# A change to a kernel

A Trainium2 kernel in raw Bass. Each change is traced through the code before it is run; then its result is given, and at the end why.

## The inputs

From the reference program:

~~~python
D_MODEL = 1024
BATCH = 1
SEQ = 1024
DEPTH = 1
DEC_BATCH = 8
DEC_SEQ = 4
PAST_LEN = 512
PAGE_SIZE = 128
SSM_WIDTH = D_MODEL // 2
SSM_GROUP = 16
N_SSM_GROUPS = SSM_WIDTH // SSM_GROUP
SSM_STATE = 64
N_HEADS = 8
HEAD_DIM = 64
ATTN_WIDTH = N_HEADS * HEAD_DIM
N_IDX_HEADS = 8
IDX_DIM = 64
TOPK_MAX = 256
Q_BLOCK = 128
N_BUCKETS = 32
MAX_DISTANCE = 128
D_FF = 4 * D_MODEL
EPS = 1e-6
IN_SPLITS = (SSM_WIDTH, ATTN_WIDTH, ATTN_WIDTH, ATTN_WIDTH, N_IDX_HEADS * IDX_DIM, IDX_DIM, N_IDX_HEADS, D_MODEL, D_MODEL)
D_IN = SSM_WIDTH + 3 * ATTN_WIDTH + N_IDX_HEADS * IDX_DIM + IDX_DIM + N_IDX_HEADS + 2 * D_MODEL
kernel_name = 'hybrid_s5_dsa_gated_decode_step'
~~~

The reference program's inputs, by name, type and shape:

~~~text
x_prompt: float32 [1, 1024, 1024]
x_sample: float32 [8, 4, 1024]
cache_k: float32 [1, 40, 128, 8, 64]
cache_v: float32 [1, 40, 128, 8, 64]
cache_kidx: float32 [1, 40, 128, 64]
state_ssm_re: float32 [1, 8, 32, 64]
state_ssm_im: float32 [1, 8, 32, 64]
page_table: int32 [8, 4]
rel_bias: float32 [32, 8]
norm1_g: float32 [1, 1024]
w_in: float32 [1, 1024, 4680]
q_norm_g: float32 [1, 64]
k_norm_g: float32 [1, 64]
ssm_a_re: float32 [1, 32, 64]
ssm_a_im: float32 [1, 32, 64]
ssm_log_dt: float32 [1, 32]
ssm_b_re: float32 [1, 32, 64, 16]
ssm_b_im: float32 [1, 32, 64, 16]
ssm_c_re: float32 [1, 32, 16, 64]
ssm_c_im: float32 [1, 32, 16, 64]
ssm_d: float32 [1, 512]
w_glu: float32 [1, 512, 512]
w_ssm_out: float32 [1, 512, 1024]
w_attn_out: float32 [1, 512, 1024]
w_o: float32 [1, 1024, 1024]
norm2_g: float32 [1, 1024]
w_up: float32 [1, 1024, 4096]
w_down: float32 [1, 4096, 1024]
~~~

## The kernel

This version passes the check below. Parts that the changes do not touch are left out, as marked.

~~~python
import math
from contextlib import ExitStack
import numpy as np
import concourse.bass as bass
from concourse import mybir
P = 128
D = 1024
KD = D // P
SEQ = 1024
NB, NS = 8, 4
T = SEQ + NB * NS
NT = SEQ // P + 1
H, HD = 8, 64
# ... lines 14 to 16 left out
L = 8
NC = SEQ // L
UC = NC + 1 + 2 * NB
YC = NC + 1 + NB
SC = UC + 1
# ... lines 22 to 26 left out
TOPK, TOPKS = 256, LS // 4
NBUCK = 32
OFF_U, OFF_Q, OFF_K, OFF_V, OFF_QI, OFF_KI, OFF_G = 0, 512, 1024, 1536, 2048, 2560, 2632
TH = T // 3
NEG = 1e38
HIDE = 1e30
FIRST = TOPK // P
# ... lines 34 to 66 left out
def hybrid_kernel(nc, a, outs):
    (y_prompt, y_sample, nk_p, nv_p, nki_p, sre_p, sim_p, nk_s, nv_s, nki_s, sre_s, sim_s) = outs
    ctx = ExitStack()
    psum = ctx.enter_context(nc.psum_tensor("psum", [P, 8, 512], F32))
    def sem(name):
        return nc.alloc_semaphore(name=name)
# ... lines 73 to 81 left out
    def view(off, *dims):
        n = int(np.prod(dims))
        assert off + n <= WORDS
        views[0] += 1
        skip = off % 8
        x = nc.alloc_sbuf_tensor_at(f"view{views[0]}_at{off}", [P, skip + n], F32,
                                    offset=ARENA_AT + 4 * (off - skip))
        return shaped(x[:, skip:skip + n], dims)
# ... lines 90 to 100 left out
        return nc.dram_tensor(name, shape, F32, kind="Internal").ap()
# ... lines 102 to 108 left out
    def small(*dims):
        v = view(small_at[0], *dims)
        small_at[0] += int(np.prod(dims))
        assert small_at[0] <= 2200
        return v
    ident = small(P)
# ... lines 115 to 119 left out
    tri = small(P)
# ... lines 121 to 130 left out
    S = view(31896, 2, GP, SC)
# ... lines 132 to 184 left out
    VSETS = [(h, g0, min(3, GP - g0)) for g0 in range(0, GP, 3) for h in range(2)]
# ... lines 186 to 192 left out
    at = 0
# ... lines 194 to 198 left out
    def keys_of(i):
        return P * (i + 1) if i < NT - 1 else LS
# ... lines 201 to 229 left out
    UNITS = [(i, h) for i in range(FIRST, NT - 1) for h in range(H)]
    PAIRS = len(UNITS) // 2 + 1
# ... lines 232 to 247 left out
    with nc.Block() as block:
# ... lines 249 to 295 left out
        pT_done = sem("s2_pT")
# ... lines 297 to 581 left out
        def _(dve):
# ... lines 583 to 682 left out
            for k in range(1, 7):
                base = (phase[:, 0, k, :], phase[:, 1, k, :])
# ... lines 685 to 707 left out
            def wide(outr, outi, ar, ai, br, bi, t):
                link(v.tensor_tensor(outr, ar, br, ALU.mult))
                link(v.tensor_tensor(t, ai, bi, ALU.mult))
                link(v.tensor_tensor(outr, outr, t, ALU.subtract))
                link(v.tensor_tensor(outi, ar, bi, ALU.mult))
                link(v.tensor_tensor(t, ai, br, ALU.mult))
                link(v.tensor_tensor(outi, outi, t, ALU.add))
# ... lines 715 to 726 left out
            rs = NB * NS
# ... lines 728 to 763 left out
            for u, (i, h) in enumerate(UNITS):
# ... lines 765 to 767 left out
                nk_ = keys_of(i)
# ... lines 769 to 783 left out
        def _(pe):
            mm, tr = nc.tensor.matmul, nc.tensor.transpose
# ... lines 786 to 899 left out
            def prompt_units(p):
                i, h = UNITS[p]
                nk_ = keys_of(i)
# ... lines 903 to 905 left out
                for n0 in range(0, nk_, 512):
                    n1 = min(nk_, n0 + 512)
# ... lines 908 to 913 left out
            def pages_T(n):
# ... lines 915 to 920 left out
                last.then_inc(pT_done, 1)
# ... lines 922 to 984 left out
    Tb = view(36760, H, 2 * P)
    qT = view(39832, 4, T)
    kT = view(44056, 4, T)
# ... lines 988 to 996 left out
    cnt = small(NTK)
    kvec = small(NTK)
    need = small(NTK)
    allow = small(NTK)
    allow2 = small(NTK)
    nudge = small(NTK)
# ... lines 1003 to 1005 left out
    H4 = WC // HD
    msq = small(2, H4)
    tb_in = sem("tb_in")
    def mask_of(i):
        return masks[0:tw(i), sc_off[i]:sc_off[i] + keys_of(i)]
    def counting(i):
        return all_scores[0:tw(i), 0:keys_of(i)] if i >= WIDE else wide_masks[0:tw(i), 0:keys_of(i)]
    def rounds_by_v(n):
        return ALONE + max(0, (n - 1) // 2)
    def rounds_by_gate(j):
        if j < 6:
            return ALONE + 4 + (2 * j) // 3
# ... lines 1018 to 1023 stand in the diff
    QJ = [(which, c, i) for which in range(2) for c in range(2) for i in range(NT)]
    LJ = [(m, t3) for t3 in range(3) for m in range(4)]
    VA = 3
    S0 = VA
# ... lines 1028 to 1035 left out
    def k_stores(n, slot):
        return len([m for m in range(2 * NT, n) if m % 3 == slot])
    with nc.Block() as block:
# ... lines 1039 to 1051 left out
        gelu_done = sem("s3_gelu")
# ... lines 1053 to 1055 left out
        masked = sem("s3_masked")
# ... lines 1057 to 1062 left out
        bank_free = sem("s3_bank_free")
# ... lines 1064 to 1076 left out
        def _(sp):
# ... lines 1078 to 1114 left out
            for h in range(H):
                sp.dma_start(Tb[:, h, :], skew(h, P, 2 * P)).then_inc(tb_in, 16)
            sp.wait_ge(masked, 1)
# ... lines 1118 to 1136 left out
        def _(pool):
            tt = nc.gpsimd.tensor_tensor
            chain = [0]
            def link(ins):
                chain[0] += 1
                ins.then_inc(pool_chain, 1)
# ... lines 1143 to 1157 left out
            for k in range(7):
# ... lines 1159 to 1165 left out
                er, ei = (phase[:, r, k, :].unsqueeze(2).broadcast_to([P, GP, n]) for r in range(2))
                fr, fi = (turn[:, r, :, 1:lo] for r in range(2))
                t1, t2 = (x[:, 0:GP * n].rearrange("p (g c) -> p g c", c=n) for x in turn_t)
                link(tt(t1, fr, er, ALU.mult))
                link(tt(t2, fi, ei, ALU.mult))
                link(tt(turn[:, 0, :, lo + 1:2 * lo], t1, t2, ALU.subtract))
                link(tt(t1, fr, ei, ALU.mult))
                link(tt(t2, fi, er, ALU.mult))
                link(tt(turn[:, 1, :, lo + 1:2 * lo], t1, t2, ALU.add))
# ... lines 1175 to 1178 left out
            pool.memset(M, 0.0).then_inc(m_zero, 1)
            for n in range(13, len(CHUNKS)):
                split_low(pool, n)
            for z in range(2):
                pool.wait_ge(wg_hi_done, z + 1)
# ... lines 1184 to 1189 stand in the diff
            def count_until(r_end):
                while counted[0] < r_end:
                    act.wait_ge(thr_done, counted[0] + 1)
                    for i in ACT_TILES:
                        j = i - FIRST
                        nc.scalar.activation(mask_of(i), scores(i), ACT.Sign, bias=thr_f[:, j:j + 1], scale=-1.0,
                                             accum_out=cnt[:, j:j + 1]).then_inc(act_counted, 1)
# ... lines 1197 to 1205 left out
            for n, (half, g0, cnt_) in enumerate(VSETS):
                act.wait_ge(mm_done, S0 + n + 1)
                for r in range(2):
                    ins = nc.scalar.activation(S[64 * half:64 * half + 64, r, g0:g0 + cnt_, 1:SC],
                                               psum[64 * r:64 * r + 64, (S0 + n) % BANKS, 0:cnt_ * UC]
                                               .rearrange("p (g c) -> p g c", c=UC), ACT.Copy)
                ins.then_inc(out_done, 1)
            act.wait_ge(mm_done, I0 + 1)
            act.wait_ge(out_done, I0)
            for r in range(2):
                ins = nc.scalar.activation(S[:, r, :, NC + 1:NC + 1 + NB].rearrange("p g b -> p b g"),
                                           psum[:, I0 % BANKS, r * P:(r + 1) * P].rearrange("p (b g) -> p b g", g=GP), ACT.Copy)
            ins.then_inc(out_done, 1)
# ... lines 1219 to 1246 left out
            def evac_T(n):
                which, c, i = QJ[n]
                act.wait_ge(T_done, n + 1)
                nc.scalar.activation((qT, kT)[which][:, 2 * c:2 * c + 2, i * P:i * P + tw(i)],
                                     psum[:, 6 + n % 2, 0:2 * P].rearrange("p (m t) -> p m t", t=P)[:, :, 0:tw(i)],
                                     ACT.Copy, scale=1.0 if which else HD ** -0.5).then_inc(T_ev, 1)
            def high_y2(t):
                act.wait_ge(gelu_done, 8)
                nc.scalar.activation(y2_hi[t], y2[:, :, TH * t:TH * (t + 1)], ACT.Copy).then_inc(y2_hi_done, 1)
            for n, (which, c, i) in enumerate(QJ):
# ... lines 1257 to 1267 left out
                if n in (2 * NT, 2 * NT + 6):
                    for mm_ in range(n // (2 * NT + 6) * 2, n // (2 * NT + 6) * 2 + 2):
                        act.wait_ge(yt_in[mm_], 16)
                        nc.scalar.activation(y2[:, mm_, 0:SEQ].rearrange("p (c t) -> p t c", t=L), Yt[:, mm_, :, 0:NC],
                                             ACT.Gelu_apprx_tanh).then_inc(gelu_done, 1)
                        nc.scalar.activation(y2[:, mm_, SEQ:T].rearrange("p (b t) -> p t b", t=NS), Yt[:, mm_, 0:NS, NC + 1:YC],
                                             ACT.Gelu_apprx_tanh).then_inc(gelu_done, 1)
                if n in (3 * NT + 1, 3 * NT + 3):
                    z = (n - 3 * NT) // 3
                    act.wait_ge(wglu_in, 16)
                    act.wait_ge(gelu_done, 8)
# ... lines 1279 to 1294 left out
        def _(pe):
            mm, tr = nc.tensor.matmul, nc.tensor.transpose
            def bank_of(n):
                if n >= BANKS:
# ... lines 1299 to 1301 left out
                    elif p_ < L0:
                        pe.wait_ge(bank_free, p_ - Q0 + 1)
# ... lines 1304 to 1352 left out
            for s_ in range(0, len(VSETS), 2):
                _, g0, cnt_ = VSETS[s_]
                outs = [bank_of(Y0 + s_ + z) for z in range(2)]
                for q in range(cnt_):
# ... lines 1357 to 1359 left out
                    for r in range(2):
                        for z in range(2):
                            rs = slice(64 * z, 64 * z + 64)
# ... lines 1363 to 1390 left out
        def _(dve):
            v = nc.vector
            chain = [0]
            def link(ins):
                chain[0] += 1
                ins.then_inc(dve_chain, 1)
# ... lines 1397 to 1410 left out
            def count(op, of):
                for j, i in enumerate(tiles):
                    if i in of:
                        ins = v.tensor_scalar(mask_of(i), scores(i), thr_f[0:tw(i), j:j + 1], None, op, ALU.add,
                                              accum_out=cnt[0:tw(i), j:j + 1])
# ... lines 1416 to 1430 left out
            def sums(z):
                for to, of in ((tb, ta), (td, tc)):
                    for g in range(GP // 2):
                        n = GP // 2 * z + g
                        ins = v.tensor_tensor_scan(to[:, g, :], r8_p[:, n:n + 1].broadcast_to([P, NC]), of[:, g, :], 0.0,
                                                   ALU.mult, ALU.add)
                link(ins)
            def out_real(z):
                sr, _, cr, ci = frame(z)
# ... lines 1440 to 1442 left out
            def out_imaginary(z):
                _, si, cr, ci = frame(z)
# ... lines 1445 to 1492 left out
            v.memset(mark, 0.0).then_inc(masked, 1)
            def stat(n):
                r = own(QJ[n][2])
                ms = msq[r, n % 2, :]
                dve.wait_ge(sq_done, n + 1)
                if n >= 2:
                    dve.wait_ge(bank_free, n - 1)
                link(v.tensor_reduce(ms, sqb[r, n % 2, :].rearrange("p (h d) -> p h d", d=HD), AX.X, ALU.add))
                link(v.tensor_scalar(ms, ms, 1.0 / HD, EPS, ALU.mult, ALU.add))
                v.reciprocal(ms, ms).then_inc(mean_done, 1)
            def apply(n):
# ... lines 1504 to 1512 left out
                v.tensor_tensor(out, psum[r, (Q0 + n) % BANKS, 0:WC].rearrange("p (h d) -> p h d", d=HD),
                                msq[r, n % 2, :].unsqueeze(2).broadcast_to([w, H4, HD]), ALU.mult).then_inc(bank_free, 1)
                dve.wait_ge(bank_free, n + 1)
                g = (qg, kg)[which]
                v.tensor_tensor(out, out, g[r, :].unsqueeze(1).broadcast_to([w, H4, HD]), ALU.mult).then_inc(nrm_done, 1)
# ... lines 1518 to 1522 left out
            dve.wait_ge(gelu_done, 8)
# ... lines 1524 to 1526 left out
            for j, (m, t3) in enumerate(LJ):
                dve.wait_ge(sig_done, j + 1)
                cols = slice(TH * t3, TH * (t3 + 1))
                v.tensor_tensor(ys_raw[:, m, cols], y2[:, m, cols], sgl[:, j % 2, :], ALU.mult).then_inc(glu_done, 1)
    spent = [tb_in, mm_done, out_done, m_zero, m_in, uy_in, st_loaded, pool_chain, turned, scanned, *v_st, *g_st, *ys_st,
             *yt_in, gelu_done, state_T, so_done, so_st, masked, thr_done, act_counted, dve_chain, sq_done, mean_done,
             root_done, bank_free, nrm_done, T_done, T_ev, *k_st, wglu_in, wg_hi_done, wg_lo_done, y2_hi_done, y2_lo0_done, y2_lo_done,
             sig_done, glu_done]
    ya_raw = view(10648, 4, T)
# ... lines 1536 to 1542 stand in the diff
    Kp = [view(19096, NPG, AW), view(6424, NPG, AW), view(8472, NPG, AW), qT[:, :, 0:AW], view(27544, NPG, AW),
          view(21144, NPG, AW), view(19096, NPG, AW), qT[:, :, 0:AW]]
    Vp = [view(23192, NPG, AW), view(14872, NPG, AW), view(16920, NPG, AW), view(25240, NPG, AW), view(29592, NPG, AW),
# ... lines 1546 to 1590 stand in the diff
        sp.dma_start(dst, a[name].rearrange("l n r h d -> (l n) r (h d)")[bass.ds(page, 1)]
                     .rearrange("n r e -> (n r) e")).then_inc(done, 16)
    def load_new_v(sp, b):
        sp.dma_start(vnew[b % 5][0:NS, :], nv[1][NS * b:NS * (b + 1), :]).then_inc(v_in[b], 16)
    page_ids = {}
    def read_pages(sp, b):
        for j in range(NPG):
            page_ids[b, j] = page_of(sp, b, j)
    def load_keys(sp, b):
        for j in range(NPG):
            load_page(sp, Kp[b][:, j, :], "cache_k", page_ids[b, j], k_in[b])
# ... lines 1602 to 1621 stand in the diff
        pv_done = sem("s6_pv")
# ... lines 1623 to 1631 stand in the diff
                sp.dma_start(vsb[:, 4 * part:4 * part + 4], nv[0].rearrange("(j p) e -> p j e", p=P)
                             [:, 4 * part:4 * part + 4]).then_inc(done, 16)
            for b in range(4):
                for h in range(H):
                    r0 = H * NS * b + NS * h
                    sp.dma_start(TbS[r0:r0 + NS, :], skew(h, NS, P + NS)).then_inc(rest_in, 16)
            for b in range(2):
                load_new_v(sp, b)
# ... lines 1640 to 1656 stand in the diff
            pool.wait_ge(pool_done, 1)
            for m in range(4):
                for half in range(2):
                    rs, h = slice(64 * half, 64 * half + 64), 2 * m + half
# ... lines 1661 to 1894 stand in the diff
    TURNS = (0, 1, 5)
    k_smp = view(38920, 4, NB * NS)
    PTb = view(39048, NPG + 1, P)
    o_sb = view(36264, AW)
    Ps = view(49564, NG, LS)
    srs = small(NG)
    nmaxS = small(NG)
# ... lines 1902 to 1907 left out
    def load_wb(eng, m):
        for r, name in enumerate(("w_ssm_out", "w_attn_out")):
            eng.dma_start(wb[m % 2][:, r], a[name].rearrange("l (k p) e -> p (l k) e", p=P)
                          [:, :, m * P:(m + 1) * P]).then_inc(wb_in[m % 2], 16)
    def own_rows(y, g, half):
        cols = slice(SEQ + NS * BG * g, SEQ + NS * BG * (g + 1))
# ... lines 1914 to 1918 left out
    with nc.Block() as block:
# ... lines 1920 to 1923 left out
        qk_done = sem("s7_qk")
        bias_done = sem("s7_bias")
        max_done = sem("s7_max")
        exp_done = sem("s7_exp")
        recip_done = sem("s7_recip")
        pT_done = sem("s7_pT")
        pT_act = sem("s7_pT_act")
        pT_dve = sem("s7_pT_dve")
        pv_done = sem("s7_pv")
# ... lines 1933 to 1939 left out
        def _(sp):
# ... lines 1941 to 1956 left out
            sp.wait_ge(pv_done, 1)
# ... lines 1958 to 1961 left out
        def _(pe):
            mm, tr = nc.tensor.matmul, nc.tensor.transpose
# ... lines 1964 to 1972 left out
            def logits(g):
                if g:
                    pe.wait_ge(exp_done, g)
                for n0, n1 in ((0, 512), (512, LS)):
                    mm(psum[:, 2 + n0 // 512, 0:n1 - n0], eselb[0:HR, BG * g:BG * (g + 1)].rearrange("p b h t -> p (b h t)"),
                       mask_of(NT - 1)[:, n0:n1], start=True, stop=False)
                pe.wait_ge(kT_act, 2 * BG * (g + 1))
                pe.wait_ge(kT_dve, 2 * BG * (g + 1))
                for n0, n1 in ((0, 512), (512, LS)):
                    for m in range(4):
                        for b in range(BG):
                            last = mm(psum[HR * b:HR * (b + 1), 2 + n0 // 512, 0:n1 - n0], Qbd[:, BG * g + b, m, :],
                                      KTs[b][:, m, n0:n1], start=False, stop=(m == 3), tile_position=(0, HR * b))
                last.then_inc(qk_done, 1)
            def probs_T(g):
                pe.wait_ge(exp_done, g + 1)
# ... lines 1989 to 1993 left out
                tr(psum[0:NS, 3, P:2 * P], Ps[:, g, PAST:LS], ident).then_inc(pT_done, 1)
            def values(g):
                pe.wait_ge(pT_act, g + 1)
                pe.wait_ge(pT_dve, g + 1)
                if g:
                    pe.wait_ge(o_done, g)
                for b in range(BG):
                    pe.wait_ge(v_in[BG * g + b], 16 * (NPG + 1))
                for j in range(NPG):
                    for b in range(BG):
                        mm(psum[HR * b:HR * (b + 1), 7, :], PTb[:, j, HR * b:HR * (b + 1)], Vp[BG * g + b][:, j, :],
                           start=(j == 0), stop=False, tile_position=(0, HR * b))
                for b in range(BG):
                    last = mm(psum[HR * b:HR * (b + 1), 7, :], PTb[0:NS, NPG, HR * b:HR * (b + 1)],
                              vnew[(BG * g + b) % 5][0:NS, :], start=False, stop=True, tile_position=(0, HR * b))
                last.then_inc(pv_done, 1)
# ... lines 2010 to 2031 left out
        def _(dve):
            v = nc.vector
            def keys(b):
                for m in (1, 3):
                    n = 4 * b + m
                    dve.wait_ge(kT_done, n + 1)
                    if b >= BG and m == 1:
                        dve.wait_ge(qk_done, 1)
# ... lines 2040 to 2042 left out
            def row_max(g):
                dve.wait_ge(qk_done, g + 1)
                x = psum[:, 2:4, :].rearrange("p a b -> p (a b)")
                v.tensor_tensor(x[:, PAST - P:LS], x[:, PAST - P:LS], TbS, ALU.add).then_inc(bias_done, 1)
                dve.wait_ge(bias_done, g + 1)
                v.tensor_reduce(nmaxS[:, g:g + 1], x[:, 0:LS], AX.X, ALU.max, negate=True).then_inc(max_done, 1)
            def inverse(g):
                dve.wait_ge(exp_done, g + 1)
                v.reciprocal(srs[:, g:g + 1], srs[:, g:g + 1]).then_inc(recip_done, 1)
            def probs(g):
                dve.wait_ge(pT_done, g + 1)
                if g:
                    dve.wait_ge(pv_done, g)
                v.tensor_copy(PTb[0:NS, NPG, :], psum[0:NS, 3, P:2 * P]).then_inc(pT_dve, 1)
            def outputs(g):
                dve.wait_ge(pv_done, g + 1)
                dve.wait_ge(recip_done, g + 1)
# ... lines 2060 to 2062 left out
            def low(g):
                dve.wait_ge(hi_done, g + 1)
                for half in range(2):
                    ins = v.tensor_tensor(own_rows(yaT[1], g, half), diagonal(half), f32(own_rows(yaT[0], g, half)),
                                          ALU.subtract)
                ins.then_inc(lo_done, 1)
# ... lines 2069 to 2087 left out
        def _(act):
# ... lines 2089 to 2095 left out
            def exps(g):
                act.wait_ge(max_done, g + 1)
                nc.scalar.activation(Ps[:, g, :], psum[:, 2:4, :].rearrange("p a b -> p (a b)")[:, 0:LS], ACT.Exp,
                                     bias=nmaxS[:, g:g + 1], accum_out=srs[:, g:g + 1]).then_inc(exp_done, 1)
# ... lines 2100 to 2105 left out
            def high(g):
                act.wait_ge(oT_done, g + 1)
                for half in range(2):
                    ins = nc.scalar.activation(own_rows(yaT[0], g, half), diagonal(half), ACT.Copy)
# ... lines 2110 to 2132 left out
        def _(pool):
# ... lines 2134 to 2231 left out
    def mixing_vector(dve):
        v = nc.vector
        for n, (m, t3) in enumerate(MJ):
# ... lines 2235 to 2237 left out
            for r in range(2):
                if n >= 2:
                    dve.wait_ge(mix_done, n - 1)
                ins = v.tensor_tensor(prod[:, n % 2, r, :], psum[:, 2 * (n % 4) + r, 0:TH], gates[:, m % 2, r, cols],
# ... lines 2242 to 2247 left out
    TQ, TF = T // 4, T // 2
# ... lines 2249 to 2252 left out
    rs = view(46472, T)
# ... lines 2254 to 2257 left out
    XG = NT // 3 * P
# ... lines 2259 to 2262 left out
    PROD = {1: (A11, B11, X), 2: (A12, B21, X), 3: (S4, B22, W), 4: (A22, T4, Z),
# ... lines 2264 to 2277 left out
    UJ = list(EJ)
# ... lines 2279 to 2350 left out
    BLOCKS = ((CA[X], 0, 0), (CA[Z], 1, 0), (c22, 1, 1), (CA[W], 0, 1))
# ... lines 2352 to 2355 left out
        _, e, s = BLOCKS[b]
# ... lines 2357 to 2423 left out
        y_done = sem("s9_y")
# ... lines 2425 to 3324 left out
~~~

## The check

Each version is built for the chip and then run in the instruction-level simulator with its race detector on. The run must end, and the outputs must be finite and agree with the reference within bounds. A version can fail by a data race, a semaphore race, a deadlock, NaN or inf, wrong values, a read of memory that it has not written, or a refusal by the build. The simulator fills memory that was never written with NaN and refuses most reads of bytes that still belong to an earlier tile. The race detector takes semaphore waits and drains, with what follows from them, as order. Queue order serves between TensorE's matmuls and transposes, except in the row-tile case below; on another engine it does not order a compute instruction's write after an earlier compute instruction's read, whatever the distance. It also counts as data races, when nothing orders them, two engines on one PSUM bank and 32-partition quadrant, reads included; two matmuls from different row tiles of one tiling mode into one bank and quadrant; and two Pool instructions in which different Q7 cores both read or both write the same 16 partitions, the cores being counted from each operand's start partition. A wait on an engine's compute instruction covers its earlier compute instructions. Most reads of SBUF or PSUM bytes last written under another tensor's name are refused, padding included.

## Change 1, to the kernel above

~~~diff
--- before.py
+++ after.py
@@ -1018,6 +1018,42 @@
         if j < 27:
             return SCAN_AT + (j - 6) // 2
         return min(32, SCAN_AT + 10 + (4 * (j - 27)) // 5)
+    TILES = (3, 0, 1, 2, 4, 5, 6, 7)
+    STEPS = []
+    for i in TILES:
+        per = 4 if i < 2 else 2 if i < 4 else 1
+        STEPS += [(i, tuple(range(m, m + per))) for m in range(0, 4, per)]
+    ROWS = [(s, i, m, hh) for s, (i, ms) in enumerate(STEPS) for m in ms for hh in range(2)]
+    MASKED = [n for n, (_, i, _, _) in enumerate(ROWS) if i >= FIRST]
+    EARLY_MASKS = 4
+    head_mask = [view(o, SEQ) for o in (38808, 49564)]
+    max_done = sem("s6_max")
+    hmask_done = sem("s6_hmask")
+    far_done = sem("s6_far")
+    tri_done = sem("s6_tri")
+    def mask_place(n):
+        _, i, m, hh = ROWS[n]
+        return (hh, 512 * (m % 2) if i < 4 else 0, keys_of(i))
+    def head_mask_of(n):
+        hh, at, nk_ = mask_place(n)
+        return head_mask[hh][:, at:at + nk_]
+    def new_far(n):
+        _, i, m, _ = ROWS[n]
+        return m < (2 if i < 4 else 1)
+    def make_mask(pool, n):
+        _, i, m, hh = ROWS[n]
+        far = keys_of(i) - 2 * P
+        h0, a0, n0 = mask_place(n)
+        for x in MASKED[::-1]:
+            h1, a1, n1 = mask_place(x)
+            if x < n and h1 == h0 and a1 < a0 + n0 and a0 < a1 + n1:
+                pool.wait_ge(max_done, x + 1)
+                break
+        if new_far(n):
+            nc.gpsimd.tensor_copy(head_mask_of(n)[:, 0:far], mask_of(i)[:, 0:far]).then_inc(far_done, 1)
+            pool.wait_ge(far_done, len([x for x in MASKED if x <= n and new_far(x)]))
+        nc.gpsimd.tensor_tensor(head_mask_of(n)[:, far:far + 2 * P], mask_of(i)[:, far:far + 2 * P],
+                                Tb[:, 2 * m + hh, :], ALU.add).then_inc(hmask_done, 1)
     def skew(h, rows_, cols):
         return bass.AP(tensor=bias_dram.tensor, offset=h * P * 3 * P + P - 1, ap=[[3 * P - 1, rows_], [1, cols]])
     GJ = [(c, m, t3) for c in range(8) for m in range(2) for t3 in range(3)]
@@ -1184,6 +1220,14 @@
                 tt(wglu_lo[:, 2 * z:2 * z + 2], wglu[:, 2 * z:2 * z + 2], f32(wglu_hi[z]), ALU.subtract).then_inc(wg_lo_done, 1)
             pool.wait_ge(y2_hi_done, 1)
             tt(y2_lo[0], y2[:, :, 0:TH], f32(y2_hi[0]), ALU.subtract).then_inc(y2_lo0_done, 1)
+            pool.wait_ge(tb_in, 16 * H)
+            for h in range(H):
+                tt(Tb[:, h, P:2 * P], Tb[:, h, P:2 * P], tri, ALU.add).then_inc(tri_done, 1)
+            pool.wait_ge(tri_done, H)
+            pool.wait_ge(masked, 1)
+            pool.wait_ge(gelu_done, 8)
+            for n in MASKED[:EARLY_MASKS]:
+                make_mask(pool, n)
         @block.scalar
         def _(act):
             counted = [ALONE]
@@ -1536,7 +1580,7 @@
     yaT = (view_r("ya_hi", 14872, 4, T), view_r("ya_lo", 10648, 4, T))
     vsb = view(27544, NT - 1, AW)
     vnew = [view(31640 + AW * b, AW) for b in range(5)]
-    Pb = view(34712, 2, SEQ)
+    Pb = [view(o, 2 * SEQ) for o in (16920, 34712)]
     PTs = [view(o + 512 * n, 4, P) for o in (32664, 21144) for n in range(4)]
     inv_b = [view(o, H, HD) for o in (25240, 25752)]
     inv_T = [view(o, 4, P) for o in (26264, 26776)]
@@ -1546,45 +1590,68 @@
           qT[:, :, AW:2 * AW], view(21144, NPG, AW), view(27544, NPG, AW)]
     Qbd = view(48280, NB, 4, H * NS)
     TbS = view(49304, P + NS)
-    head_mask = [view(o, SEQ) for o in (38808, 49564)]
     eselb = view(49436, P).bitcast(BF16).rearrange("p (b h t) -> p b h t", h=H, t=NS)
     rsum = small(NT - 1, H)
-    nmax = small(2)
-    nmax2 = small(2, 2)
+    nmax = small(2, 8)
     k_in = [sem(f"k_in{q}") for q in range(NB)]
     v_in = [sem(f"v_in{q}") for q in range(NB)]
-    PAIRS = [(i, m) for i in range(NT - 1) for m in range(4)]
-    NPAIR = len(PAIRS)
-    WIDE_ROWS = 4
-    U_WIDE = 4 * WIDE_ROWS
+    NSTEP = len(STEPS)
     ON_ACT, ON_DVE = 0, 1
+    rows_of = [[n for n, row in enumerate(ROWS) if row[0] == s] for s in range(NSTEP)]
     groups = []
-    p_groups = []
+    step_groups = []
     inv_group = {}
-    for u, (i, m) in enumerate(PAIRS):
-        p_groups.append([])
-        for hh in range(2):
-            for b0 in range(0, i + 1, 4):
-                eng = hh if i < WIDE_ROWS else (ON_ACT if b0 else ON_DVE)
-                p_groups[u].append(len(groups))
-                groups.append((u, hh, b0, min(4, i + 1 - b0), eng))
-        if i and m == (1 if i < WIDE_ROWS else 0):
-            inv_group[i - 1] = len(groups)
-            groups.append((u, 0, -1, 4, ON_ACT))
-    inv_group[NT - 2] = len(groups)
-    groups.append((NPAIR, 0, -1, 4, ON_ACT))
+    for s, (i, ms) in enumerate(STEPS):
+        turns = [(n, b) for n in rows_of[s] for b in range(i + 1)]
+        quads = [turns[x:x + 4] for x in range(0, len(turns), 4)]
+        step_groups.append([])
+        for q, quad in enumerate(quads):
+            step_groups[s].append(len(groups))
+            groups.append((s, quad, ON_ACT if q < (len(quads) + 1) // 2 else ON_DVE))
+        if ms[-1] == 3:
+            inv_group[i] = len(groups)
+            groups.append((s, None, ON_ACT))
+    LATE = len(step_groups[0])
     def turn_bank(g):
-        return 4 + g % 2 if groups[g][0] < U_WIDE else 6
+        return g if g < LATE else 4 + (g - LATE) % 3
     def taken(g, eng):
-        return len([n for n in range(g + 1) if groups[n][4] == eng])
+        return len([n for n in range(g + 1) if groups[n][2] == eng])
     def slot(g):
-        return len([n for n in range(g) if groups[n][2] >= 0])
+        return len([n for n in range(g) if groups[n][1]])
     def in_slot(n):
-        return [g for g in range(len(groups)) if groups[g][2] >= 0][n]
-    def last_of(u, hh):
-        return [g for g in p_groups[u] if groups[g][1] == hh][-1]
-    def values_bank(i):
-        return 6 + i % 2 if i < WIDE_ROWS else 7
+        return [g for g in range(len(groups)) if groups[g][1]][n]
+    def place_of(n, b):
+        return [(g, groups[g][1].index((n, b))) for g in step_groups[ROWS[n][0]] if (n, b) in groups[g][1]][0]
+    def tile_ends(s):
+        return 0 <= s < NSTEP and STEPS[s][1][-1] == 3
+    def order_of(i):
+        return TILES.index(i)
+    def banks_of(n):
+        s, i, m, hh = ROWS[n]
+        ms = STEPS[s][1]
+        nk_ = keys_of(i)
+        base = 4 if s == 1 else 0
+        if nk_ > 512:
+            return base + 2 * hh, 0
+        per = 512 // nk_
+        each = (len(ms) + per - 1) // per
+        return base + each * hh + ms.index(m) // per, ms.index(m) % per * nk_
+    def held_banks(n):
+        b0 = banks_of(n)[0]
+        return set(range(b0, b0 + (keys_of(ROWS[n][1]) + 511) // 512))
+    def row_of(n):
+        nk_ = keys_of(ROWS[n][1])
+        b0, at = banks_of(n)
+        return psum[:, b0:b0 + (nk_ + 511) // 512, :].rearrange("p a b -> p (a b)")[:, at:at + nk_]
+    def p_of(n):
+        s, i, _, _ = ROWS[n]
+        nk_ = keys_of(i)
+        r = n - rows_of[s][0]
+        return Pb[s % 2][:, r * nk_:(r + 1) * nk_]
+    def nmax_of(n):
+        s = ROWS[n][0]
+        r = n - rows_of[s][0]
+        return nmax[:, s % 2, r:r + 1]
     def page_of(sp, b, j):
         return sp.value_load(pt[0:1, b * NPG + j:b * NPG + j + 1], min_val=0, max_val=n_phys - 1)
     def load_page(sp, dst, name, page, done):
@@ -1602,20 +1669,11 @@
     def load_values(sp, b):
         for j in range(NPG):
             load_page(sp, Vp[b][:, j, :], "cache_v", page_ids[b, j], v_in[b])
-    def row_bank(u, hh):
-        if u < U_WIDE:
-            return 2 * (u % 2) + hh
-        return 2 * ((2 * (u - U_WIDE) + hh) % 3)
-    def row_of(u, hh):
-        nk_ = keys_of(PAIRS[u][0])
-        b0 = row_bank(u, hh)
-        return psum[:, b0:b0 + (nk_ + 511) // 512, :].rearrange("p a b -> p (a b)")[:, 0:nk_]
     with nc.Block() as block:
         first_in = sem("s6_first_in")
         rest_in = sem("s6_rest_in")
         pool_done = sem("s6_pool")
         qk_done = sem("s6_qk")
-        max_done = sem("s6_max")
         exp_done = sem("s6_exp")
         pT_done = sem("s6_pT")
         out_of = [sem("s6_out_act"), sem("s6_out_dve")]
@@ -1623,9 +1681,6 @@
         recip_done = sem("s6_recip")
         inv_done = sem("s6_inv")
         y_done = sem("s6_y")
-        hmask_done = sem("s6_hmask")
-        far_done = sem("s6_far")
-        tri_done = sem("s6_tri")
         @block.sync
         def _(sp):
             for part, done in ((0, first_in), (1, rest_in)):
@@ -1640,17 +1695,19 @@
             for b in range(3):
                 read_pages(sp, b)
                 load_keys(sp, b)
-                load_values(sp, b)
+                if b < 2:
+                    load_values(sp, b)
             for b in range(3, NB):
                 read_pages(sp, b)
-            sp.wait_ge(qk_done, 2 * U_WIDE)
+            sp.wait_ge(qk_done, 2 * 4 * 4)
             load_keys(sp, 3)
+            sp.wait_ge(pT_done, step_groups[NSTEP - 2][-1] + 1)
+            load_values(sp, 2)
             sp.wait_ge(rest_in, 16 * (4 * H + 1))
         @block.gpsimd
         def _(pool):
-            pool.wait_ge(tb_in, 16 * H)
-            for h in range(H):
-                nc.gpsimd.tensor_tensor(Tb[:, h, P:2 * P], Tb[:, h, P:2 * P], tri, ALU.add).then_inc(tri_done, 1)
+            for n in MASKED[EARLY_MASKS:8]:
+                make_mask(pool, n)
             pool.memset(Qbd, 0.0).then_inc(pool_done, 1)
             pool.tensor_copy(eselb[0:NB * NS], hideb[0:NB * NS, 0:NB * NS].rearrange("p (b t) -> p b t", t=NS)
                              .unsqueeze(2).broadcast_to([NB * NS, NB, H, NS]))
@@ -1661,234 +1718,174 @@
                     pool.tensor_copy(Qbd[rs, :, m, NS * h:NS * (h + 1)],
                                      qT[rs, m, SEQ:T].rearrange("p (b t) -> p b t", t=NS)).then_inc(pool_done, 1)
             pool.wait_ge(pool_done, 9)
-            for u in range(4 * FIRST, NPAIR):
-                i, m = PAIRS[u]
-                far = keys_of(i) - 2 * P
-                for hh in range(2):
-                    if u > 4 * FIRST:
-                        pool.wait_ge(max_done, 2 * (u - 1) + hh + 1)
-                    if m == 0:
-                        pool.tensor_copy(head_mask[hh][:, 0:far], mask_of(i)[:, 0:far]).then_inc(far_done, 1)
-                        pool.wait_ge(far_done, 2 * (i - FIRST) + hh + 1)
-                    nc.gpsimd.tensor_tensor(head_mask[hh][:, far:far + 2 * P], mask_of(i)[:, far:far + 2 * P],
-                                            Tb[:, 2 * m + hh, :], ALU.add).then_inc(hmask_done, 1)
+            for n in MASKED[8:]:
+                make_mask(pool, n)
         @block.tensor
         def _(pe):
             mm, tr = nc.tensor.matmul, nc.tensor.transpose
-            def rows_free(u):
-                if u > U_WIDE:
-                    pe.wait_ge(exp_done, 2 * u - 1)
-                elif u == U_WIDE:
-                    pe.wait_ge(exp_done, 2 * u)
-                elif u >= 2:
-                    pe.wait_ge(exp_done, 2 * u - 2)
-                if u == U_WIDE + 1:
-                    for eng in (ON_ACT, ON_DVE):
-                        last_g = [g for g in p_groups[U_WIDE - 1] if groups[g][4] == eng][-1]
-                        pe.wait_ge(out_of[eng], taken(last_g, eng))
-            def products(u, n0, last_span):
-                i, m = PAIRS[u]
-                n1 = min(keys_of(i), n0 + 512)
-                for hh in range(2):
-                    rs = slice(64 * hh, 64 * hh + 64)
-                    ins = mm(psum[:, row_bank(u, hh) + n0 // 512, 0:n1 - n0], qT[rs, m, i * P:(i + 1) * P], kT[rs, m, n0:n1],
-                             start=True, stop=True)
-                    if last_span:
-                        ins.then_inc(qk_done, 1)
-            def logits(u):
-                i = PAIRS[u][0]
-                rows_free(u)
-                spans = list(range(0, keys_of(i), 512))[::-1]
-                for n0 in spans:
-                    products(u, n0, n0 == 0)
+            def row_free(n):
+                s = ROWS[n][0]
+                if s < 2:
+                    return
+                if s in (2, 3):
+                    for g in step_groups[0]:
+                        if turn_bank(g) in held_banks(n):
+                            pe.wait_ge(out_of[groups[g][2]], taken(g, groups[g][2]))
+                if s > 2:
+                    pe.wait_ge(max_done, 1 + max(x for x in range(rows_of[s][0]) if held_banks(x) & held_banks(n)))
+            def logits(s):
+                i, ms = STEPS[s]
+                nk_ = keys_of(i)
+                for k, m in enumerate(ms):
+                    for n0 in list(range(0, nk_, 512))[::-1]:
+                        n1 = min(nk_, n0 + 512)
+                        for hh in range(2):
+                            n = rows_of[s][2 * k + hh]
+                            row_free(n)
+                            rs = slice(64 * hh, 64 * hh + 64)
+                            ins = mm(row_of(n)[:, n0:n1], qT[rs, m, i * P:(i + 1) * P], kT[rs, m, n0:n1], start=True, stop=True)
+                            if n0 == 0:
+                                ins.then_inc(qk_done, 1)
             def bank_free(g):
-                before = g - 1 if turn_bank(g) == 6 else g - 2
-                if before >= 0 and turn_bank(before) == turn_bank(g):
-                    eng = groups[before][4]
-                    pe.wait_ge(out_of[eng], taken(before, eng))
-                elif turn_bank(g) == 6:
-                    pe.wait_ge(y_done, WIDE_ROWS - 1)
-            def turn_p(u, n):
-                g = p_groups[u][n]
-                _, hh, b0, cnt_, _ = groups[g]
-                pe.wait_ge(exp_done, 2 * u + hh + 1)
-                bank_free(g)
-                for b in range(cnt_):
-                    last = tr(psum[:, turn_bank(g), b * P:(b + 1) * P], Pb[:, hh, (b0 + b) * P:(b0 + b + 1) * P], ident)
-                last.then_inc(pT_done, 1)
-            def values(u, j0, j1):
-                i, m = PAIRS[u]
-                if j0 == 0:
-                    if u == 0:
-                        pe.wait_ge(first_in, 16)
-                    if (i, m) == (4, 0):
-                        pe.wait_ge(rest_in, 16 * (4 * H + 1))
-                    if m == 0 and i >= 2:
-                        pe.wait_ge(y_done, i - 1 if i < WIDE_ROWS else i)
-                    for eng in (ON_ACT, ON_DVE):
-                        last_g = [g for g in p_groups[u] if groups[g][4] == eng][-1]
-                        pe.wait_ge(out_of[eng], taken(last_g, eng))
-                for j in range(j0, j1):
-                    for hh in range(2):
-                        h = 2 * m + hh
-                        g = [g for g in p_groups[u] if groups[g][1] == hh][j // 4]
-                        last = mm(psum[64 * hh:64 * hh + 64, values_bank(i), m * P:(m + 1) * P],
-                                  vsb[:, j, h * HD:(h + 1) * HD], PTs[slot(g) % 8][:, j % 4, :],
-                                  start=(j == 0), stop=(j == i))
-                if j1 == i + 1:
-                    last.then_inc(pv_done, 1)
+                if turn_bank(g) >= 4 and g - 3 >= LATE:
+                    eng = groups[g - 3][2]
+                    pe.wait_ge(out_of[eng], taken(g - 3, eng))
+            def turn_p(s):
+                for g in step_groups[s]:
+                    quad = groups[g][1]
+                    bank_free(g)
+                    for x, (n, b) in enumerate(quad):
+                        pe.wait_ge(exp_done, n + 1)
+                        last = tr(psum[:, turn_bank(g), x * P:(x + 1) * P], p_of(n)[:, b * P:(b + 1) * P], ident)
+                    last.then_inc(pT_done, 1)
+            def values(s):
+                i, ms = STEPS[s]
+                if s == 0:
+                    pe.wait_ge(first_in, 16)
+                    pe.wait_ge(max_done, rows_of[1][-1] + 1)
+                if (i, ms[0]) == (4, 0):
+                    pe.wait_ge(rest_in, 16 * (4 * H + 1))
+                if ms[0] == 0 and s:
+                    pe.wait_ge(y_done, order_of(i))
+                for eng in (ON_ACT, ON_DVE):
+                    pe.wait_ge(out_of[eng], taken([g for g in step_groups[s] if groups[g][2] == eng][-1], eng))
+                for k, m in enumerate(ms):
+                    for j in range(i + 1):
+                        for hh in range(2):
+                            h = 2 * m + hh
+                            g, x = place_of(rows_of[s][2 * k + hh], j)
+                            last = mm(psum[64 * hh:64 * hh + 64, 7, m * P:(m + 1) * P], vsb[:, j, h * HD:(h + 1) * HD],
+                                      PTs[slot(g) % 8][:, x, :], start=(j == 0), stop=(j == i))
+                last.then_inc(pv_done, 1)
             def inverses(i):
                 g = inv_group[i]
                 bank_free(g)
-                pe.wait_ge(inv_done, i + 1)
-                x = inv_b[i % 2].rearrange("p h d -> p (h d)")
+                pe.wait_ge(inv_done, order_of(i) + 1)
+                x = inv_b[order_of(i) % 2].rearrange("p h d -> p (h d)")
                 for m in range(4):
                     last = tr(psum[:, turn_bank(g), m * P:(m + 1) * P], x[:, m * P:(m + 1) * P], ident)
                 last.then_inc(pT_done, 1)
-            def narrow(u):
-                i, m = PAIRS[u]
-                logits(u + 1)
-                turn_p(u, 0)
-                turn_p(u, 1)
-                if m == 1 and i:
-                    inverses(i - 1)
-                if u:
-                    values(u - 1, 0, PAIRS[u - 1][0] + 1)
-            def wide(u):
-                i, m = PAIRS[u]
-                blocks = PAIRS[u - 1][0] + 1
-                c1 = blocks // 2
-                c2 = blocks - 1 if m == 0 else blocks
-                if u + 1 < NPAIR:
-                    rows_free(u + 1)
-                    products(u + 1, 512, False)
-                turn_p(u, 0)
-                if u + 1 < NPAIR:
-                    products(u + 1, 0, True)
-                turn_p(u, 1)
-                values(u - 1, 0, c1)
-                turn_p(u, 2)
-                values(u - 1, c1, c2)
-                turn_p(u, 3)
-                if m == 0:
-                    values(u - 1, c2, blocks)
-                    inverses(i - 1)
             logits(0)
-            for u in range(U_WIDE):
-                narrow(u)
-            for u in range(U_WIDE, NPAIR):
-                wide(u)
-            inverses(NT - 2)
-            values(NPAIR - 1, 0, NT - 1)
+            logits(1)
+            turn_p(0)
+            for s in range(1, NSTEP):
+                if s + 1 < NSTEP:
+                    logits(s + 1)
+                values(s - 1)
+                turn_p(s)
+                if tile_ends(s):
+                    inverses(STEPS[s][0])
+            values(NSTEP - 1)
         @block.vector
         def _(dve):
             v = nc.vector
-            def row_max(u, hh):
-                i, m = PAIRS[u]
+            def row_max(n):
+                s, i, m, hh = ROWS[n]
                 nk_ = keys_of(i)
-                n = 2 * u + hh
-                nmax = nmax2[:, u % 2, hh:hh + 1]
                 dve.wait_ge(qk_done, n + 1)
-                x = row_of(u, hh)
-                if u >= 2:
-                    dve.wait_ge(exp_done, n - 3)
+                if s >= 2:
+                    dve.wait_ge(pT_done, step_groups[s - 2][-1] + 1)
                 if i < FIRST:
-                    dve.wait_ge(tri_done, min(H, 2 * m + hh + 1) if i == 0 else H)
+                    dve.wait_ge(tri_done, H)
                     added = Tb[:, 2 * m + hh, 2 * P - nk_:2 * P]
                 else:
-                    dve.wait_ge(hmask_done, n - 8 * FIRST + 1)
-                    added = head_mask[hh][:, 0:nk_]
-                v.tensor_tensor_reduce(out=x, in0=x, in1=added, scale=-1.0, scalar=3e38, op0=ALU.add,
-                                       op1=ALU.min, accum_out=nmax).then_inc(max_done, 1)
-            def evac(u, n):
-                g = p_groups[u][n]
+                    dve.wait_ge(hmask_done, MASKED.index(n) + 1)
+                    added = head_mask_of(n)
+                v.tensor_tensor_reduce(out=p_of(n), in0=row_of(n), in1=added, scale=-1.0, scalar=3e38, op0=ALU.add,
+                                       op1=ALU.min, accum_out=nmax_of(n)).then_inc(max_done, 1)
+            def evac(g):
                 dve.wait_ge(pT_done, g + 1)
                 if slot(g) >= 8:
                     dve.wait_ge(pv_done, groups[in_slot(slot(g) - 8)][0] + 1)
-                w = groups[g][3]
+                w = len(groups[g][1])
                 v.tensor_copy(PTs[slot(g) % 8][:, 0:w, :],
                               psum[:, turn_bank(g), 0:w * P].rearrange("p (b t) -> p b t", t=P)).then_inc(out_of[ON_DVE], 1)
             def invert(i):
-                dve.wait_ge(exp_done, H * (i + 1))
+                k = order_of(i)
+                dve.wait_ge(exp_done, max(n for n, row in enumerate(ROWS) if row[1] == i) + 1)
                 v.reciprocal(rsum[:, i, :], rsum[:, i, :]).then_inc(recip_done, 1)
-                dve.wait_ge(recip_done, i + 1)
-                if i >= 2:
-                    dve.wait_ge(pT_done, inv_group[i - 2] + 1)
-                v.tensor_copy(inv_b[i % 2], rsum[:, i, :].unsqueeze(2).broadcast_to([P, H, HD])).then_inc(inv_done, 1)
+                dve.wait_ge(recip_done, k + 1)
+                if k >= 2:
+                    dve.wait_ge(pT_done, inv_group[TILES[k - 2]] + 1)
+                v.tensor_copy(inv_b[k % 2], rsum[:, i, :].unsqueeze(2).broadcast_to([P, H, HD])).then_inc(inv_done, 1)
             def finish(i):
-                dve.wait_ge(pv_done, 4 * (i + 1))
+                dve.wait_ge(pv_done, max(s for s, step in enumerate(STEPS) if step[0] == i) + 1)
                 dve.wait_ge(out_of[ON_ACT], taken(inv_group[i], ON_ACT))
-                v.tensor_tensor(ya_raw[:, :, i * P:(i + 1) * P], psum[:, values_bank(i), :].rearrange("p (m t) -> p m t", t=P),
-                                inv_T[i % 2], ALU.mult).then_inc(y_done, 1)
-            dve.wait_ge(tb_in, 16 * H)
-            row_max(0, 0)
-            row_max(0, 1)
-            for u, (i, m) in enumerate(PAIRS[:U_WIDE]):
-                row_max(u + 1, 0)
-                row_max(u + 1, 1)
-                if m == 0 and i:
-                    invert(i - 1)
-                evac(u, 1)
-                if m == 2 and i:
-                    finish(i - 1)
-            invert(WIDE_ROWS - 1)
-            for u in range(U_WIDE, NPAIR):
-                i, m = PAIRS[u]
-                evac(u, 0)
-                if m == 1:
-                    finish(i - 1)
-                if u + 1 < NPAIR:
-                    row_max(u + 1, 0)
-                evac(u, 2)
-                if u + 1 < NPAIR:
-                    row_max(u + 1, 1)
-                if m == 3:
-                    invert(i)
-            finish(NT - 2)
+                v.tensor_tensor(ya_raw[:, :, i * P:(i + 1) * P], psum[:, 7, :].rearrange("p (m t) -> p m t", t=P),
+                                inv_T[order_of(i) % 2], ALU.mult).then_inc(y_done, 1)
+            for n in rows_of[0] + rows_of[1]:
+                row_max(n)
+            for s in range(NSTEP):
+                if s:
+                    ahead = rows_of[s + 1] if s + 1 < NSTEP else []
+                    for n in ahead[:1]:
+                        row_max(n)
+                    if tile_ends(s):
+                        invert(STEPS[s][0])
+                    for n in ahead[1:]:
+                        row_max(n)
+                    if tile_ends(s - 1):
+                        finish(STEPS[s - 1][0])
+                for g in step_groups[s]:
+                    if groups[g][2] == ON_DVE:
+                        evac(g)
+            finish(TILES[-1])
         @block.scalar
         def _(act):
-            def evac(u, n):
-                g = p_groups[u][n]
+            def evac(g):
                 act.wait_ge(pT_done, g + 1)
                 if slot(g) >= 8:
                     act.wait_ge(pv_done, groups[in_slot(slot(g) - 8)][0] + 1)
-                w = groups[g][3] * P
+                w = len(groups[g][1]) * P
                 nc.scalar.activation(PTs[slot(g) % 8].rearrange("p b t -> p (b t)")[:, 0:w], psum[:, turn_bank(g), 0:w],
                                      ACT.Copy).then_inc(out_of[ON_ACT], 1)
             def take_inverses(i):
                 g = inv_group[i]
+                k = order_of(i)
                 act.wait_ge(pT_done, g + 1)
-                if i >= 2:
-                    act.wait_ge(y_done, i - 1)
-                nc.scalar.activation(inv_T[i % 2].rearrange("p m t -> p (m t)"), psum[:, turn_bank(g), :],
+                if k >= 2:
+                    act.wait_ge(y_done, k - 1)
+                nc.scalar.activation(inv_T[k % 2].rearrange("p m t -> p (m t)"), psum[:, turn_bank(g), :],
                                      ACT.Copy).then_inc(out_of[ON_ACT], 1)
-            def exps(u, hh):
-                i, m = PAIRS[u]
-                act.wait_ge(max_done, 2 * u + hh + 1)
-                if u:
-                    act.wait_ge(pT_done, last_of(u - 1, hh) + 1)
-                nc.scalar.activation(Pb[:, hh, 0:keys_of(i)], row_of(u, hh), ACT.Exp, bias=nmax2[:, u % 2, hh:hh + 1],
-                                     scale=-1.0,
+            def exps(n):
+                _, i, m, hh = ROWS[n]
+                act.wait_ge(max_done, n + 1)
+                nc.scalar.activation(p_of(n), p_of(n), ACT.Exp, bias=nmax_of(n), scale=-1.0,
                                      accum_out=rsum[:, i, 2 * m + hh:2 * m + hh + 1]).then_inc(exp_done, 1)
-            exps(0, 0)
-            exps(0, 1)
-            for u, (i, m) in enumerate(PAIRS[:U_WIDE]):
-                evac(u, 0)
-                if m == 1 and i:
-                    take_inverses(i - 1)
-                exps(u + 1, 0)
-                exps(u + 1, 1)
-            for u in range(U_WIDE, NPAIR):
-                i, m = PAIRS[u]
-                if u > U_WIDE:
-                    exps(u, 1)
-                evac(u, 1)
-                if u + 1 < NPAIR:
-                    exps(u + 1, 0)
-                evac(u, 3)
-                if m == 0:
-                    take_inverses(i - 1)
-            take_inverses(NT - 2)
+            for n in rows_of[0]:
+                exps(n)
+            for s in range(NSTEP):
+                ahead = rows_of[s + 1] if s + 1 < NSTEP else []
+                early = len(ahead) // 2 if s else 0
+                for n in ahead[:early]:
+                    exps(n)
+                for g in step_groups[s]:
+                    if groups[g][2] == ON_ACT and groups[g][1]:
+                        evac(g)
+                for n in ahead[early:]:
+                    exps(n)
+                if tile_ends(s):
+                    take_inverses(STEPS[s][0])
     spent += [v8_st, *w_raw_in, w_hi_done, w_lo_done, uc_in, first_in, rest_in, pool_done, qk_done, max_done, exp_done, pT_done, *out_of, pv_done, recip_done,
               inv_done, y_done, hmask_done, far_done, tri_done]
     KTs = [view(o, 4, LS) for o in (34200, 36856, 46120, 44056)]
~~~

### Trace

1. The hunks in order.
   - Hunk 1: defines `TILES`, `STEPS`, `ROWS`, `MASKED` and `make_mask`. Moves `head_mask` (38808, 49564) and the semaphores `max_done`, `hmask_done`, `far_done`, `tri_done` ahead of the s3 block.
   - Hunk 2: the s3 Pool stream adds `tri` to `Tb` and makes the first four masks.
   - Hunk 3: `Pb` becomes two views of 2048 words, at 16920 and 34712.
   - Hunk 4: `nmax` is (2, 8); new groups, turn banks, row banks and `p_of`.
   - Hunks 5 and 6: `row_bank` and the local semaphores go.
   - Hunk 7: the sync stream delays `load_values(sp, 2)`.
   - Hunks 8 and 9: Pool, PE, DVE and ACT streams of s6 rewritten.

2. The tables. `STEPS` gives s0 = (3,(0,1)), s1 = (3,(2,3)), s2 = (0, four m), s3 = (1, four m), s4 and s5 = tile 2, and s6 to s21 one m each of tiles 4 to 7, so `NSTEP` = 22. `ROWS` has 64 entries: n0-3 in s0, n4-7 in s1, n8-15 in s2, n16-23 in s3, n24-31 in s4 and s5, then two per step. The order inside s0 is n0 = (m0, hh0), n1 = (m0, hh1), n2 = (m1, hh0), n3 = (m1, hh1). `FIRST` is 2, so `MASKED` is n0-7 and n24-63.

3. Early masks. For n0-3, `mask_place` gives (0,0), (1,0), (0,512), (1,512), each 512 wide. No two overlap, so no `max_done` wait is needed. `far` is 256; the copies raise `far_done` to 1, 2, 3, 4 and each is waited for. `Tb` is covered by `tb_in` at 128 and `tri_done` at 8; the masks by `masked`. Is anything of s3 still live at 38808 to 39832 or 49564 to 50588 when these are written? The other views of that block are left out, so only the wait `pool.wait_ge(gelu_done, 8)` shows the intent, and this place stays open.

4. Later masks. n4 = (m2, hh0) falls on (0,0) over n0 and waits `max_done` 1. n24 (tile 2, 384 wide at 0) overlaps n4 and waits `max_done` 5. DVE signals `max_done` in row order, because its calls are rows 0 to 7 and then each following step's rows ascending. Closed by `pool.wait_ge(max_done, x + 1)`.

5. Sync stream. `load_keys(sp, 3)` overwrites `qT` columns 0 to 511, tiles 0 to 3, which are rows n0-31. The wait `2 * 4 * 4` = 32 on `qk_done` covers them. `Vp[2]` at 16920 is `Pb[0]`'s memory; even steps use `Pb[0]`, and the last is step 20. The load waits for that step's last transpose by `step_groups[NSTEP - 2][-1] + 1`. Both close.

6. Row banks of s0, by `banks_of`. `nk_` is 512, which is not above 512, so `per` = 1 and `each` = (2 + 1 - 1) // 1 = 2. The bank is `base + each * hh + ms.index(m) // per`:
   - n0: bank 0
   - n1: bank 2
   - n2: bank 1
   - n3: bank 3

   For s1, n4, n5, n6, n7 get banks 4, 6, 5, 7.

7. Turn banks of s0. `turns` is n0 b0-3, n1 b0-3, n2 b0-3, n3 b0-3, so each quad is one row and `LATE` = 4. `turn_bank(g)` returns g for g below 4. Group 1 therefore transposes row n1 into bank 1, while bank 1 holds the logits of n2. Row order and bank order differ.

8. What holds back group 1's transposes until DVE has read bank 1? The reader is `row_max(2)`: `in0=row_of(n)`, `out=p_of(n)`, which is signalled as `max_done` 3. On PE the order is `logits(0)`, `logits(1)`, `turn_p(0)`. In both logits calls `row_free` returns at once for `s < 2`. In `turn_p`, `bank_free(1)` tests `turn_bank(g) >= 4`, which is false, so it waits for nothing. What remains is `pe.wait_ge(exp_done, n + 1)` with n = 1, so `exp_done` at 2.

9. What follows from `exp_done` 2: ACT ran `exps(0)` and `exps(1)`, the latter after `act.wait_ge(max_done, n + 1)`, which is `max_done` at 2. That covers `row_max(0)` and `row_max(1)` only. `row_max(2)` is third on DVE and is ordered after PE's logits by `qk_done` 3, but no later PE wait before group 1 names it. PE thus writes bank 1, all four quadrants, with a DVE read of the same bank unordered against it. The Trainium skill's PSUM page states that a TensorE write and a VectorE read of one bank and quadrant collide, and that the guard has to be by bank and quadrant. It is also a write over unread data: the transpose would replace n2's logits.

10. The other three groups. Group 0 writes bank 0, read by `row_max(0)`; `exp_done` 1 implies `max_done` 1. Group 2 writes bank 2, row n1; `exp_done` 3 implies `max_done` 3. Group 3 writes bank 3, row n3; `exp_done` 4 implies `max_done` 4. These close; only group 1 is short, by one row.

11. Could `values(0)`'s wait for `max_done` 8 cover it? It is issued after `turn_p(0)`, in the loop at s = 1 and after `logits(2)`, so it comes too late for group 1. It does cover bank 7 (n7) and the turn banks 4 to 6 of `turn_p(1)`.

12. Later steps. `logits(2)` takes banks 0 and 1 and waits for `out_of` of groups 0 and 1. `logits(3)` takes banks 0 to 3 and waits for all four, plus `max_done` of the last overlapping row. From s4 on, the `max_done` wait covers banks 0-3, while turn banks 4, 5, 6 cycle behind `groups[g - 3]`. A `Pb` half is reused after the transposes of step s-2 through `dve.wait_ge(pT_done, ...)`. These close.

13. Progress at the start: ACT runs `exps(0)` to `exps(3)` and then evacuates groups 0 and 1; DVE does rows 0 to 7 and then groups 2 and 3; Pool's n4-7 need only `max_done` 1 to 4. No cycle appears.

14. Weighing: the unordered pair in bank 1 does not depend on hidden lines, because every wait of the s6 streams that bears on it is printed, and it is absent on every schedule. Step 3's open place is only a possibility. A detector that follows semaphore order should report the transpose of group 1 against `row_max(2)` early in s6. The forecast is a data race on PSUM.

Verdict before the run: it fails with a data race (chance of passing: 4 in 100).

### Result

The version failed with a data race.

~~~text
PsumBankConflict: PSUM bank conflict (core 0): PE WRITE(psum) and the earlier DVE READ(psum) both use PSUM bank 1, partitions 0-31, and nothing orders them: the earlier instruction is DVE instruction #823 and engine PE is only synchronized with DVE instructions through #822.
Prior Instruction I-10000 : DVE TENSOR_TENSOR_REDUCE_ADD_MIN wait:S[s6_hmask]>=3 out=[dt.float32@view117_at16920_8181_set+1024:[[2048, 128], [1, 512]], dt.float32@view148_at1990_8212_set+8:[[22, 128], [1, 1]]] in=[dt.float32@psum_set+512:[[4096, 128], [1, 512]], dt.float32@view108_at38808_3188_set+512:[[1024, 128], [1, 512]], 300000000000000000000000000000000000000, -1] isa_opcode=174 verify=True op_name=TENSOR_TENSOR_REDUCE_ADD_MIN rd1_en=True subdim=0 shape=CustomDveShape.TTSS imm2=0.0 row=1 perf_max=0 stateful=False 
Current Instruction I-8780 :  PE Matmult wait:S[s6_exp]>=2 out=[dt.float32@psum_set+512:[[4096, 128], [1, 128]]] in=[dt.float32@view1_at0_49_set:[[128, 128], [1, 128]], dt.float32@view117_at16920_8181_set+512:[[2048, 128], [1, 128]]] start_tensor_calc=True stop_tensor_calc=True is_transpose=True tile_size=(128, 128) tile_position=(0, 0) 
~~~

## Trying a fix

Steps 7 to 9 found this fault: `return g if g < LATE` sends group 1 (n1's transposes, the PE write waiting for `s6_exp` 2) into bank 1, whose logits `row_max(2)`, DVE #823, still reads; `max_done` 2 covers only #822. The bank should follow the group's own row. Step 12 missed the same bank slip within s2 and s3, where `row_max(8)` may read bank 0 beside n10's matmul.

~~~diff
--- before.py
+++ after.py
@@ -1614,5 +1614,5 @@
     LATE = len(step_groups[0])
     def turn_bank(g):
-        return g if g < LATE else 4 + (g - LATE) % 3
+        return banks_of(groups[g][1][0][0])[0] if g < LATE else 4 + (g - LATE) % 3
     def taken(g, eng):
         return len([n for n in range(g + 1) if groups[n][2] == eng])
@@ -1803,5 +1803,5 @@
                 s, i, m, hh = ROWS[n]
                 nk_ = keys_of(i)
-                dve.wait_ge(qk_done, n + 1)
+                dve.wait_ge(qk_done, 1 + max(x for x in rows_of[s] if held_banks(x) & held_banks(n)))
                 if s >= 2:
                     dve.wait_ge(pT_done, step_groups[s - 2][-1] + 1)
~~~

Groups 0 to 3 now use banks 0, 2, 1, 3, each after its own row's maximum, and `row_free` follows through `turn_bank`. In s2 and s3 a maximum waits until every logits matmul of its bank is done; those matmuls wait only for earlier steps' rows and evacuations, so no cycle appears. The counts stay whole. The remaining risk is a fault further on: memory reused under `Pb` or the masks, or left-out lines that the early stop hid. Chance of passing: 77 in 100.

The patched version passed the check.

The run confirms that both patched lines together pass; no chip ran it. The patch cures the fault: groups 0 to 3 take the banks of their own rows. The second hunk was not tested alone, so the need for it rests on the code. It gives up an overlap in s2 and s3: `row_max` now waits for every logits matmul of its bank. The printed code shows no further place to mend.

## Why change 1 failed

The rule is the one of step 9, from the Trainium skill's PSUM page and the check: a TensorE write and a VectorE read of one bank and quadrant must be ordered, whichever columns they touch. Before the change the bank map gave this: `turn_bank` used banks 4 and 5, then 6, while `row_bank` used banks 0 to 3 in the narrow steps, and both rows of a pair had banks of their own.

The same rule decides the second place, which no run reported: rows of one step that share a bank. A chip can be harmed: an overlap raises `PSUM_COLLISION`, and an early transpose overwrites unread logits.

The trace in hindsight. The forecast was right. Steps 6 to 9 decided it, and the message confirms them. Step 1 is false in its last item: the diff has eight hunks, not nine, and the rewrite of the Pool stream begins in hunk 7.

Step 12 is false in "These close". In s2, `per` is 4 and `each` 1, so n8 and n10 share bank 0. Of that step's writes `row_max(8)` waits only for `qk_done` 9, while PE writes n10 with no wait on that read. In s3, n16 and n18 share bank 0 likewise. The trace checked a step's writes against earlier steps, not its own rows.

Step 3's doubt rested on left-out lines. The patched version leaves the early masks as they were, so the check does not object to them; a chip is not settled.

To carry over. When PSUM rows are read and their banks then reused for transposes, write out the bank of each row and each transpose group, and check that what is waited for before a write, with what follows from it, puts the write after the reads of that very bank. Do the same for rows of one step that share a bank, where a reader may start while the next row is still being written.
